# A change to a kernel

A Trainium2 kernel in raw Bass. Each change is traced through the code before it is run; then its result is given, and at the end why.

## The inputs

From the reference program:

~~~python
D_MODEL = 2048
BATCH = 1
SEQ = 1024
DEPTH = 1
HEAD_DIM = 128
N_HEADS = D_MODEL // HEAD_DIM
SB_HEADS = N_HEADS // 2
DSA_HEADS = N_HEADS - SB_HEADS
DSA_KV_HEADS = 2
D_SB = SB_HEADS * HEAD_DIM
D_DSA = DSA_HEADS * HEAD_DIM
D_KV = DSA_KV_HEADS * HEAD_DIM
D_MIX = D_SB + D_DSA
IDX_HEADS = 16
IDX_DIM = 64
TOPK_MAX = 256
ROPE_THETA = 500000.0
ROPE_FRACTION_DIV = 4
Q_BLOCK = 128
EPS = 1e-6
D_IN = 4 * D_SB + 2 * D_DSA + 2 * D_KV + IDX_HEADS * IDX_DIM + IDX_DIM + IDX_HEADS
kernel_name = "hybrid_stickbreak_dsa_block"
_drawn_inputs = setup_inputs
def setup_inputs(seed: int = 0) -> dict:
    key = jax.random.key(seed)
    ks = jax.random.split(key, 8)
    x = jax.random.normal(ks[0], (BATCH, SEQ, D_MODEL), jnp.float32)
    positions = jnp.broadcast_to(jnp.arange(SEQ, dtype=jnp.int32)[None], (BATCH, SEQ))
    norm_g = 1.0 + 0.02 * jax.random.normal(ks[1], (DEPTH, D_MODEL), jnp.float32)
    w_in = jax.random.normal(ks[2], (DEPTH, D_MODEL, D_IN), jnp.float32) * D_MODEL ** -0.5
    sb_out_g = 1.0 + 0.02 * jax.random.normal(ks[3], (DEPTH, D_SB), jnp.float32)
    dsa_out_g = 1.0 + 0.02 * jax.random.normal(ks[4], (DEPTH, D_DSA), jnp.float32)
    w_out = jax.random.normal(ks[5], (DEPTH, D_MIX, D_MODEL), jnp.float32) * D_MIX ** -0.5
    final_g = 1.0 + 0.02 * jax.random.normal(ks[6], (D_MODEL,), jnp.float32)
    return {"x": x, "positions": positions, "norm_g": norm_g, "w_in": w_in,
            "sb_out_g": sb_out_g, "dsa_out_g": dsa_out_g, "w_out": w_out,
            "final_g": final_g}
def setup_inputs(seed=0):
    import zlib
    import numpy as np
    out = dict(_drawn_inputs(seed))
    spreads = {}
    factors = {}
    for name, (base, spread) in spreads.items():
        noise = np.random.default_rng([zlib.crc32(name.encode()), seed]).standard_normal(out[name].shape)
        drawn = base * np.exp(spread * noise) if base else spread * noise
        out[name] = __import__('jax').numpy.asarray(drawn.astype(out[name].dtype))
    for name, factor in factors.items():
        out[name] = (out[name] * factor).astype(out[name].dtype)
    return out
~~~

## The kernel

This version passes the check below. Parts that the changes do not touch are left out, as marked.

~~~python
from contextlib import ExitStack
import numpy as np
import concourse.bass as bass
from concourse import mybir
F32 = mybir.dt.float32
F32R = mybir.dt.float32r
BF16 = mybir.dt.bfloat16
I32 = mybir.dt.int32
ALU = mybir.AluOpType
ACT = mybir.ActivationFunctionType
AX = mybir.AxisListType
ds = bass.ds
P = 128
SEQ = 1024
# ... lines 15 to 20 left out
IDX_HEADS = 16
IDX_DIM = 64
# ... lines 23 to 25 left out
KT = D_MODEL // P
ST = SEQ // P
HALF = SEQ // 2
QUARTER = SEQ // 4
GRAN = 2
KG = KT // GRAN
# ... lines 32 to 38 left out
IDX_BLKS = 1 + IDX_HEADS * IDX_DIM // P
# ... lines 40 to 48 left out
FREE_BLKS = 4
# ... lines 50 to 58 left out
TRIG_BLKS = 3
# ... lines 60 to 67 left out
def normalise(nc, sem, x, norm_g, ident_d, y_hi, y_lo):
    with ExitStack() as ctx:
        sb = lambda name, shape, dt=F32: ctx.enter_context(nc.sbuf_tensor(name, shape, dt))
# ... lines 71 to 74 left out
        sumsq = sb("sumsq", [P, 2])
        root = sb("root", [P, 2])
# ... lines 77 to 79 left out
        turned = [ctx.enter_context(nc.psum_tensor(f"turned{j}", [P, 4, P], F32)) for j in range(4)]
        x_in = [sem("x_in0"), sem("x_in1")]
        g_in, ident_in, eps_set = sem("g_in"), sem("ident_in"), sem("eps_set")
        summed, rooted, inverted, y_made = sem("summed"), sem("rooted"), sem("inverted"), sem("y_made")
        tile_turned, hi_made, lo_made = sem("tile_turned"), sem("hi_made"), sem("lo_made")
        block = ctx.enter_context(nc.Block())
        @block.sync
        def _(sp):
# ... lines 88 to 96 left out
        def _(pool):
            nc.gpsimd.memset(eps[:], EPS).then_inc(eps_set, 1)
        @block.scalar
        def _(act):
            act.wait_ge(eps_set, 1)
            def root_of_mean(i, b):
                t = 2 * i + b
                act.wait_ge(x_in[b], 16 * (i + 1))
                nc.scalar.activation(squares[:], x_sb[b][:], ACT.Square,
                                     accum_out=sumsq[:, b:b + 1]).then_inc(summed, 1)
# ... lines 107 to 124 left out
        def _(dve):
            dve.wait_ge(g_in, 16)
            def make_y(i, b, first):
                t = 2 * i + b
                dve.wait_ge(rooted, t + 1)
                nc.vector.reciprocal(rstd[:, b:b + 1], root[:, b:b + 1]).then_inc(inverted, 1)
# ... lines 131 to 151 left out
        def _(pe):
            pe.wait_ge(ident_in, 16)
            def turn(i, b, first):
                t = 2 * i + b
                pe.wait_ge(y_made, t + 1)
                for j in range(4):
                    if not first:
                        pe.wait_ge(lo_made, 4 * t + j - 3)
                    for k in range(4):
                        mm = nc.tensor.transpose(turned[j][:, k, :],
                                                 y_sb[b][:, (4 * j + k) * P:(4 * j + k + 1) * P], ident[:])
                    mm.then_inc(tile_turned, 1)
# ... lines 164 to 168 left out
def project(nc, sem, w_in, positions, inv_freq, sin_sign, trig, window, ident_d, y_hi, y_lo, proj, sel_bias):
    with ExitStack() as ctx:
        sb = lambda name, shape, dt=F32: ctx.enter_context(nc.sbuf_tensor(name, shape, dt))
        ps = lambda name, shape: ctx.enter_context(nc.psum_tensor(name, shape, F32))
        w_raw = [sb(f"w_raw{g}", [P, KG, P]) for g in range(GRAN)]
# ... lines 174 to 201 left out
        w_loaded = [sem(f"w_loaded{g}") for g in range(GRAN)]
        hi_made, lo_made = sem("w_hi_made"), sem("w_lo_made")
        g0_used, half_done, evacuated, stored = sem("g0_used"), sem("half_done"), sem("evacuated"), sem("stored")
        prep_in, prep_set, k_step, k_rotated, k_ready = sem("prep_in"), sem("prep_set"), sem("k_step"), sem("k_rotated"), sem("k_ready")
        k_hi_made = sem("k_hi_made")
        tile_in, queries_in, q_step, q_rotated = sem("tile_in"), sem("queries_in"), sem("q_step"), sem("q_rotated")
        q_hi_made, q_ready = sem("q_hi_made"), sem("q_ready")
        iw_turned, iw_ready = sem("iw_turned"), sem("iw_ready")
        scored, relued, summed = sem("scored"), sem("relued"), sem("head_summed")
        pos_in, trig_step, sines, table_out = sem("pos_in"), sem("trig_step"), sem("sines"), sem("table_out")
        rot_in, rot_step, rot_made, rot_stored = sem("rot_in"), sem("rot_step"), sem("rot_made"), sem("rot_stored")
        topk_step, bias_made, bias_stored = sem("topk_step"), sem("bias_made"), sem("bias_stored")
# ... lines 214 to 217 left out
        def wait(eng, s, value):
            if not (isinstance(value, int) and value <= 0):
                eng.wait_ge(s, value)
        GROUPS = [(0, 2, HALF), (2, 4, SEQ)]
        assert SEL0 + 2 == HALF // P and SEL0 + 6 == ST
        N_SEL0 = IDX_BLKS + FREE_BLKS
        @block.sync
        def _(sp):
            def load_block(n, first=False):
                for g in range(GRAN):
                    if not first:
                        sp.wait_ge(lo_made, 2 * n + g - 1)
                    sp.dma_start(w_raw[g][:], w_in[n, g]).then_inc(w_loaded[g], 16)
# ... lines 231 to 233 left out
            def load_keys():
                sp.wait_ge(stored, 16 * IDX_BLKS)
# ... lines 236 to 246 left out
                for s in range(4):
                    part = slice(32 * s, 32 * s + 32)
                    cols = slice(QUARTER * s, QUARTER * s + QUARTER)
                    sp.dma_start(rot_table[part], trig.rearrange("f p s -> p f s")[ROWS_DSA, :, cols]).then_inc(prep_in, 16)
# ... lines 251 to 338 left out
        def _(pool):
# ... lines 340 to 344 left out
        def _(act):
            def hi_part(n, g, first=False):
# ... lines 347 to 352 left out
                nc.scalar.activation(w_hi[g][:], w_raw[g][:], ACT.Copy).then_inc(hi_made, 1)
            def evacuate(n, s, first=False):
# ... lines 355 to 357 left out
                nc.scalar.activation(stage[:, s * HALF:(s + 1) * HALF], acc[s][:], ACT.Copy).then_inc(evacuated, 1)
# ... lines 359 to 362 left out
            def query_parts(u, half_no):
                n = 2 * u + half_no
                act.wait_ge(q_rotated, n + 1)
                if half_no == 0:
                    wait(act, scored, IDX_HEADS * u)
# ... lines 368 to 377 left out
            evacuate(0, 0, True)
            for n in range(1, TRIG_BLKS + 1):
                split_and_finish(n)
                evacuate(n, 0)
                if n == TRIG_BLKS - 1:
# ... lines 383 to 394 stand in the diff
                n = N_SEL0 + SEL_BLKS * u
                query_parts(u, 0)
                hi_part(n, 0)
                hi_part(n, 1)
                evacuate(n - 1, 1)
# ... lines 400 to 406 left out
                with act.Fori(1, SEL_BLKS) as j:
                    split_and_finish(n + j)
                    evacuate(n + j, 0)
            for u0, count, keys in GROUPS:
# ... lines 411 to 413 left out
                with act.Fori(u0, u0 + count) as u:
# ... lines 415 to 417 left out
        def _(dve):
# ... lines 419 to 422 left out
            def trig_tables():
# ... lines 424 to 428 left out
                def part(which):
# ... lines 430 to 495 left out
                dve.sem_clear(topk_step)
            lo_part(0, 0)
            lo_part(0, 1)
            trig_ops = trig_tables()
            for n in range(1, TRIG_BLKS + 1):
# ... lines 501 to 512 stand in the diff
                n = N_SEL0 + SEL_BLKS * u
                rotate_queries(u, 0)
                query_lo(u, 0)
                lo_part(n, 0)
                lo_part(n, 1)
                rotate_queries(u, 1)
# ... lines 519 to 526 left out
                with dve.Fori(2, SEL_BLKS) as j:
# ... lines 528 to 542 left out
        def _(pe):
            def project_block(n, first=False, beside=None):
                for s in range(2):
# ... lines 546 to 548 left out
                    for g in range(GRAN):
                        if s == 0:
                            pe.wait_ge(lo_made, 2 * n + g + 1)
                        for k in range(KG):
                            kk = g * KG + k
# ... lines 554 to 557 left out
                            mm = nc.tensor.matmul(acc[s][:], w_lo[g][:, k, :], y_hi[:, kk, cols],
                                                  start=False, stop=kk == KT - 1)
                            if g == 0 and s == 1 and k == KG - 1:
                                mm.then_inc(g0_used, 1)
                            if kk == KT - 1:
                                mm.then_inc(half_done, 1)
                            if beside:
                                beside(KT * s + kk)
            def score(u, step, keys, first):
# ... lines 567 to 582 left out
                for c in range(0, keys, HALF):
                    out = rel[h % 2][:, c:c + HALF]
                    nc.tensor.matmul(out, q_parts[:, h, :], k_hi[:, c:c + HALF], start=True, stop=False)
                    mm = nc.tensor.matmul(out, q_parts[:, h, :], k_lo[:, c:c + HALF], start=False, stop=True)
                mm.then_inc(scored, 1)
            project_block(0, True)
            with pe.Fori(1, N_SEL0) as n:
                project_block(n)
            def selected(u, keys, first):
                n = N_SEL0 + SEL_BLKS * u
                project_block(n, beside=lambda step: score(u, step, keys, first))
                with pe.Fori(1, SEL_BLKS) as j:
                    project_block(n + j)
            for u0, count, keys in GROUPS:
# ... lines 597 to 599 left out
                with pe.Fori(u0, u0 + count) as u:
                    selected(u, keys, False)
LAG = 3
HEADS_PER_PASS = 2
SB, DSA = range(HEADS_PER_PASS)
PASSES = SB_HEADS
assert SB_HEADS == DSA_HEADS
# ... lines 607 to 632 stand in the diff
def groups_of(kind, arg):
    if kind == "turn_v":
        return [0, CH]
    return [0, CH] if arg % ST >= CH else [0]
GROUP_NO = {}
for _, _, kind_, arg_ in IN_TIME:
    if kind_ in ("turn", "turn_v"):
        for j0_ in groups_of(kind_, arg_):
            GROUP_NO[kind_, arg_, j0_] = len(GROUP_NO)
GROUPS_PER_PASS = len(GROUP_NO)
assert GROUPS_PER_PASS % 2 == 0
STAT_NO = {(kind_, arg_): n_ for n_, (_, _, kind_, arg_) in
           enumerate(e for e in IN_TIME if e[2] in ("sumsq", "spread"))}
STATS = len(STAT_NO)
# ... lines 647 to 653 stand in the diff
            yield kind, p, arg
        elif not first:
            yield kind, p - 1, arg
def left_over(p, pe=False):
    for step, _, kind, arg in EVENTS[pe]:
        if step >= UNITS:
            yield kind, p, arg
def attend(nc, sem, proj, mixed_t, head_g, ident_d, strict_d, window, sel_bias):
    half_groups = GROUPS_PER_PASS // 2
    with ExitStack() as ctx:
        sb = lambda name, shape, dt=F32: ctx.enter_context(nc.sbuf_tensor(f"a_{name}", shape, dt))
        ps = lambda name, shape: ctx.enter_context(nc.psum_tensor(f"a_{name}", shape, F32))
        sm = lambda name: sem(f"a_{name}")
        both = range(HEADS_PER_PASS)
        qk = [[sb(f"qk{b}{x}", [P, SEQ]) for x in range(2)] for b in both]
        qk_hi = [[sb(f"qk_hi{b}{x}", [P, SEQ], F32R) for x in range(2)] for b in both]
        qk_lo = [[sb(f"qk_lo{b}{x}", [P, SEQ], F32R) for x in range(2)] for b in both]
        v_t = [sb(f"v_t{b}", [P, SEQ]) for b in both]
        gate = [sb(f"gate{b}", [P, SEQ]) for b in both]
# ... lines 673 to 679 stand in the diff
        newton = sb("newton", [P, ST])
        silu = [sb(f"silu{b}", [P, SEQ]) for b in both]
        squares = [sb(f"squares{c}", [P, HALF]) for c in range(2)]
        ones = sb("ones", [P, 1])
        ident = sb("ident", [P, P])
        g_sb = [sb(f"g{b}", [P, 8]) for b in both]
# ... lines 686 to 693 left out
        tr = [ps(f"tr{r}", [P, CH, P]) for r in range(2)]
        pv = ps("pv", [P, HALF])
        ss = ps("ss", [P, HALF])
        qk_in = [sm(f"qk_in{b}") for b in both]
        v_in = [sm(f"v_in{b}") for b in both]
        gate_in = [sm(f"gate_in{b}") for b in both]
        hi_made = [sm(f"hi_made{b}") for b in both]
        lo_made = [sm(f"lo_made{b}") for b in both]
# ... lines 702 to 708 left out
        copied = [sm(f"copied{r}") for r in range(2)]
        pv_done, pv_read, squared, ss_done, ss_read = sm("pv_done"), sm("pv_read"), sm("squared"), sm("ss_done"), sm("ss_read")
# ... lines 711 to 714 left out
        def wait(eng, s, value):
            if not (isinstance(value, int) and value <= 0):
                eng.wait_ge(s, value)
        def group(p, kind, arg, j0):
            no = GROUP_NO[kind, arg, j0]
            return no % 2, half_groups * p + no // 2 + 1
        def tiles_in(kind, arg, j0):
            return CH if kind == "turn_v" else min(CH, arg % ST + 1 - j0)
        def wait_slot_free(eng, p, u):
            pu, uu = (p, u - RING) if u >= RING else (p - 1, u - RING + UNITS)
            bank, done = group(pu, "turn", uu, groups_of("turn", uu)[-1])
            wait(eng, turned[bank], done)
        def chunk_no(p, b, c):
            return 2 * HEADS_PER_PASS * p + 2 * b + c
        def copy_group(eng, op, bank, p, kind, arg):
            for j0 in groups_of(kind, arg):
                at, done = group(p, kind, arg, j0)
                if at != bank:
                    continue
                n = tiles_in(kind, arg, j0)
                wait(eng, turned[bank], done)
# ... lines 736 to 745 stand in the diff
                p, u = p - 1, u + UNITS
            wait(eng, sems[u // ST], ST * p + u % ST + 1 if not isinstance(p, int) or p >= 0 else 0)
        @block.sync
        def _(sp):
            def load_operands(p, b, kv, first=False):
                n_q, n_k, n_v = ((B_SBQ + p, B_SBK + p, B_SBV + p) if b == SB
# ... lines 752 to 756 left out
                if not first:
                    sp.wait_ge(scored, UNITS * (p - 1) + ST * b + LAG + 1)
                sp.dma_start(v_t[b][:], proj[n_v]).then_inc(v_in[b], 16)
            def load_gate(p, b, first=False):
                if not first:
                    sp.wait_ge(gated, HEADS_PER_PASS * (p - 1) + b + 1)
                sp.dma_start(gate[b][:], proj[(B_SBG, B_DG)[b] + p]).then_inc(gate_in[b], 16)
            def store(p, b):
                sp.wait_ge(mixed, 2 * (HEADS_PER_PASS * p + b + 1))
                sp.dma_start(mixed_t[SB_HEADS * b + p], o[b][:]).then_inc(stored[b], 16)
            load_operands(0, SB, None, True)
# ... lines 768 to 802 left out
        def pool_events(pool, events):
            for kind, p, arg in events:
                if kind == "scores" and arg < ST:
                    r, n = arg % RING, (arg + 1) * P
                    pool.wait_ge(scanned, ST * p + arg + 1)
                    nc.gpsimd.tensor_tensor(w[r][:, 0:n - 1], w[r][:, 0:n - 1], stay[arg % STAY_RING][:, 1:n],
                                            ALU.mult).then_inc(w_ready[SB], 1)
                elif kind == "values":
                    b, c = arg
                    no = chunk_no(p, b, c)
                    part = o[b][:, c * HALF:(c + 1) * HALF]
                    pool.wait_ge(pv_read, no + 1)
                    wait(pool, ss_done, no - 1)
                    nc.gpsimd.tensor_tensor(squares[c][:], part, part, ALU.mult).then_inc(squared, 1)
                elif kind == "root":
                    pool.wait_ge(sigmoided, HEADS_PER_PASS * p + arg + 1)
                    nc.gpsimd.tensor_tensor(silu[arg][:], silu[arg][:], gate[arg][:], ALU.mult).then_inc(gated, 1)
        @block.gpsimd
        def _(pool):
# ... lines 822 to 829 left out
        def _(act):
            def copy(dst, src):
                return nc.scalar.activation(dst, src, ACT.Copy)
            def hi_part(p, b, x):
                if x == 0:
                    act.wait_ge(qk_in[b], 32 * (p + 1))
                    wait(act, scored, UNITS * (p - 1) + ST * (b + 1))
                copy(qk_hi[b][x][:], qk[b][x][:]).then_inc(hi_made[b], 1)
            def run(events):
                for kind, p, arg in events:
                    if kind == "scores":
                        r, n = arg % RING, (arg % ST + 1) * P
                        unit = UNITS * p + arg
                        if arg < ST:
                            act.wait_ge(scored, unit + 1)
                            wait_slot_free(act, p, arg)
                            wait(act, w_ready[SB], ST * p + arg - STAY_RING + 1)
                            nc.scalar.activation(w[r][:, 0:n], sc[arg % 2][:, 0:n], ACT.Sigmoid, scale=SCALE)
                            nc.scalar.activation(stay[arg % STAY_RING][:, 0:n], sc[arg % 2][:, 0:n], ACT.Sigmoid,
                                                 scale=-SCALE).then_inc(sc_read[SB], 1)
                        else:
                            act.wait_ge(sc_read[DSA], ST * p + arg - ST + 1)
                            nc.scalar.activation(w[r][:, 0:n], w[r][:, 0:n], ACT.Exp, bias=low[:, r:r + 1],
# ... lines 853 to 859 stand in the diff
                        no = chunk_no(p, b, c)
                        act.wait_ge(pv_done, no + 1)
                        if c == 0:
                            wait(act, stored[b], 16 * p)
                        copy(o[b][:, c * HALF:(c + 1) * HALF], pv[:]).then_inc(pv_read, 1)
                    elif kind == "root":
                        b = arg
                        act.wait_ge(gate_in[b], 16 * (p + 1))
                        wait(act, mixed, 2 * (HEADS_PER_PASS * (p - 1) + b + 1))
                        nc.scalar.activation(silu[b][:], gate[b][:], ACT.Sigmoid).then_inc(sigmoided, 1)
            for x in range(2):
                hi_part(0, SB, x)
            run(in_order(0, first=True))
            with act.Fori(1, PASSES - 1) as p:
                run(in_order(p))
            run(in_order(PASSES - 1, last=True))
            run(left_over(PASSES - 1))
        @block.vector
        def _(dve):
            def run(events):
                for kind, p, arg in events:
                    r = arg % RING if kind in ("scores", "norm") else None
                    if kind == "scores":
                        n = (arg % ST + 1) * P
                        unit = UNITS * p + arg
                        if arg < ST:
                            dve.wait_ge(sc_read[SB], ST * p + arg + 1)
                            back = stay[arg % STAY_RING][:, 0:n][:, ::-1]
                            nc.vector.tensor_tensor_scan(back, back, back, 1.0, ALU.mult, ALU.bypass).then_inc(scanned, 1)
                        else:
# ... lines 890 to 894 left out
                            nc.vector.tensor_tensor_reduce(
                                out=w[r][:, 0:n], in0=sc[arg % 2][:, 0:n], in1=bias[:, arg % ST, 0:n], scale=-SCALE,
                                scalar=3.0e38, op0=ALU.add, op1=ALU.min, accum_out=low[:, r:r + 1]).then_inc(sc_read[DSA], 1)
                    elif kind == "norm" and arg >= ST:
                        n = (arg % ST + 1) * P
                        unit = ST * p + arg - ST
                        dve.wait_ge(exped, unit + 1)
                        nc.vector.reciprocal(inv[:, r:r + 1], den[:, r:r + 1]).then_inc(inverted, 1)
# ... lines 903 to 909 stand in the diff
                    elif kind == "sumsq":
                        b, c = arg
                        use = STATS * p + STAT_NO[kind, arg]
                        dve.wait_ge(ss_done, use + 1)
                        nc.vector.tensor_scalar(var[b][:, CH * c:CH * c + CH], ss[:, 0:CH], 1.0 / HEAD_DIM, EPS,
                                                ALU.mult, ALU.add).then_inc(ss_read, 1)
                    elif kind == "root":
                        root(p, arg)
                    elif kind == "spread":
                        b, c = arg
                        use = STATS * p + STAT_NO[kind, arg]
                        n = chunk_no(p, b, c)
                        part = o[b][:, c * HALF:(c + 1) * HALF]
                        dve.wait_ge(ss_done, use + 1)
                        nc.vector.scalar_tensor_tensor(part, part, g_sb[b][:, ds(p, 1)], ss[:],
                                                       ALU.mult, ALU.mult).then_inc(ss_read, 1)
                        dve.wait_ge(ss_read, use + 1)
                        dve.wait_ge(gated, HEADS_PER_PASS * p + b + 1)
                        nc.vector.tensor_tensor(part, part, silu[b][:, c * HALF:(c + 1) * HALF],
# ... lines 929 to 933 left out
            def root(p, b):
# ... lines 935 to 941 left out
                dve.wait_ge(ss_read, STATS * p + STAT_NO["sumsq", (b, 1)] + 1)
                link(nc.vector.tensor_scalar(t.bitcast(I32), x.bitcast(I32), 1, None, ALU.logical_shift_right))
                link(nc.vector.tensor_scalar(r.bitcast(I32), t.bitcast(I32), -1.0, float(0x5f3759df), ALU.mult, ALU.add))
                for step in range(3):
                    link(nc.vector.scalar_tensor_tensor(t, r, -0.5, r, ALU.mult, ALU.mult))
                    link(nc.vector.tensor_tensor(t, t, x, ALU.mult))
                    last = nc.vector.scalar_tensor_tensor(r, t, 1.5, r, ALU.add, ALU.mult)
                    if step < 2:
                        link(last)
                last.then_inc(rooted, 1)
# ... lines 952 to 966 left out
        def _(pe):
            def run(events):
                for kind, p, arg in events:
                    if kind == "scores":
# ... lines 971 to 976 left out
                        for c in range(0, keys, HALF):
                            end = max(min(c + HALF, keys), c + MIN_COLS)
                            masked = b == SB and c + HALF >= keys
# ... lines 980 to 983 left out
                            mm = nc.tensor.matmul(out, q_hi[:, rows], k_lo[:, c:end], start=False, stop=not masked)
                            if masked:
                                mm = nc.tensor.matmul(sc[arg % 2][:, i * P:keys], ident16[:], strict[:],
                                                      start=False, stop=True)
                        mm.then_inc(scored, 1)
                    elif kind in ("turn", "turn_v"):
# ... lines 990 to 993 left out
                            src = v_t[arg]
                            pe.wait_ge(v_in[arg], 16 * (p + 1))
                        for j0 in groups_of(kind, arg):
                            bank, done = group(p, kind, arg, j0)
                            wait(pe, copied[bank], done - 1)
# ... lines 999 to 1017 stand in the diff
                        wait(pe, ss_read, STATS * p + STAT_NO[kind, arg])
                        for j in range(CH):
                            mm = nc.tensor.matmul(ss[:, j:j + 1], squares[c][:, j * P:(j + 1) * P], ones[:],
                                                  start=True, stop=True)
                        mm.then_inc(ss_done, 1)
                    elif kind == "spread":
                        b, c = arg
                        pe.wait_ge(rooted, HEADS_PER_PASS * p + b + 1)
                        wait(pe, ss_read, STATS * p + STAT_NO[kind, arg])
                        for j in range(CH):
                            i = CH * c + j
                            mm = nc.tensor.matmul(ss[:, j * P:(j + 1) * P], rstd[b][:, i:i + 1].broadcast_to([P, P]),
                                                  ident[:], start=True, stop=True)
                        mm.then_inc(ss_done, 1)
# ... lines 1032 to 1034 left out
            run(in_order(0, first=True, pe=True))
            with pe.Fori(1, PASSES - 1) as p:
                run(in_order(p, pe=True))
            run(in_order(PASSES - 1, last=True, pe=True))
            run(left_over(PASSES - 1, pe=True))
def output(nc, sem, mixed_t, w_out, x, final_g, out):
# ... lines 1041 to 1047 stand in the diff
        m_raw = sb("m_raw", [P, KT, HALF])
        m_hi = sb("m_hi", [P, KT, HALF], F32R)
        m_lo = sb("m_lo", [P, KT, HALF], F32R)
        w_raw = [sb(f"wo_raw{r}", [P, HALF]) for r in range(WR)]
        w_hi = [sb(f"wo_hi{r}", [P, HALF], F32R) for r in range(WR)]
        w_lo = [sb(f"wo_lo{r}", [P, HALF], F32R) for r in range(WR)]
        x2 = sb("x2", [P, ST, D_MODEL])
        g_sb = sb("final_g_sb", [P, D_MODEL])
        squares = sb("squares_o", [P, HT, HALF], BF16)
        eps = sb("eps_o", [P, 1])
        parts = sb("parts", [P, ST, NC])
# ... lines 1059 to 1065 stand in the diff
        k_done, added, squared = sem("k_done"), sem("added"), sem("o_squared")
        totalled, rooted, scaled, fin_step, stored = sem("totalled"), sem("o_rooted"), sem("o_scaled"), sem("o_fin_step"), sem("o_stored")
        block = ctx.enter_context(nc.Block())
        STEPS = KT - 1 + HT
        def k_used(it, k):
# ... lines 1071 to 1091 stand in the diff
            with sp.Fori(1, NC) as c:
                load_w(NC + c, c)
        @block.gpsimd
        def _(pool):
            nc.gpsimd.memset(eps[:], EPS).then_inc(eps_set, 1)
            pool.wait_ge(w_lo_made, KT // 2)
            for t in range(HT):
# ... lines 1099 to 1106 stand in the diff
            for t in range(ST):
                pool.wait_ge(scaled, t + 1)
                pool.dma_start(out[t * P:(t + 1) * P, :], x2[:, t, :]).then_inc(stored, 16)
            pool.wait_ge(stored, 16 * ST)
        @block.scalar
# ... lines 1112 to 1119 stand in the diff
            def w_part(it, k, first=False):
                r = k % WR
                act.wait_ge(w_in[r], 16 * ((KT // WR) * it + k // WR + 1))
                if not (first and k < WR):
                    act.wait_ge(k_done, k_used(it, k - WR))
                nc.scalar.activation(w_hi[r][:], w_raw[r][:], ACT.Copy).then_inc(w_hi_made, 1)
            def square(it, h, c):
                for t in range(HT):
# ... lines 1128 to 1130 left out
                    nc.scalar.activation(squares[:, t, :], x2[:, HT * h + t, ds(c * HALF, HALF)], ACT.Square,
                                         accum_out=parts[:, HT * h + t, ds(c, 1)]).then_inc(squared, 1)
            def root(h):
# ... lines 1134 to 1137 left out
            def chunk(it, h, c):
                for k in range(KT):
                    w_part(it, k)
                    if k == WR - 1:
# ... lines 1142 to 1167 left out
        def _(dve):
# ... lines 1169 to 1172 left out
            def w_part(it, k):
                r = k % WR
                dve.wait_ge(w_hi_made, KT * it + k + 1)
                nc.vector.tensor_tensor(w_lo[r][:], w_raw[r][:], w_hi[r][:].bitcast(F32),
                                        ALU.subtract).then_inc(w_lo_made, 1)
            def add(it, h, c):
                dve.wait_ge(x_in, 16 * HT * (h + 1))
                for t in range(HT):
                    dve.wait_ge(k_done, STEPS * it + KT + t)
                    part = x2[:, HT * h + t, ds(c * HALF, HALF)]
                    nc.vector.tensor_tensor(part, acc[t][:], part, ALU.add).then_inc(added, 1)
# ... lines 1184 to 1204 left out
            def chunk(it, h, c):
# ... lines 1206 to 1237 left out
        def _(pe):
            def chunk(it, h, c0, first=False):
                for k in range(KT):
                    r = k % WR
                    pe.wait_ge(w_lo_made, KT * it + k + 1)
                    if c0:
                        pe.wait_ge(m_lo_made, KT * h + k + 1)
                    for t in range(HT):
# ... lines 1246 to 1250 left out
                        mm = nc.tensor.matmul(acc[t][:], m_lo[:, k, rows], w_hi[r][:], start=False, stop=k == KT - 1)
                        if k == KT - 1 or t == HT - 1:
                            mm.then_inc(k_done, 1)
# ... lines 1254 to 1257 left out
def hybrid_block(nc, x, positions, norm_g, w_in, head_g, w_out, final_g, inv_freq, sin_sign, ident, strict,
# ... lines 1259 to 1262 left out
    mixed_t = nc.dram_tensor("mixed_t", [KT, P, SEQ], F32, kind="Internal").ap()
    with ExitStack() as ctx:
        sem = lambda name: ctx.enter_context(nc.semaphore(name))
        with ExitStack() as held:
            y_hi = held.enter_context(nc.sbuf_tensor("y_hi", [P, KT, SEQ], F32R))
            y_lo = held.enter_context(nc.sbuf_tensor("y_lo", [P, KT, SEQ], F32R))
            normalise(nc, sem, x, norm_g, ident, y_hi, y_lo)
            project(nc, sem, w_in, positions, inv_freq, sin_sign, trig, window, ident, y_hi, y_lo, proj, sel_bias)
        attend(nc, sem, proj, mixed_t, head_g, ident, strict, window, sel_bias)
        output(nc, sem, mixed_t, w_out, x, final_g, out)
# ... lines 1273 to 1309 left out
~~~

## The check

Each version is built for the chip and then run in the instruction-level simulator with its race detector on. The run must end, and the outputs must be finite and agree with the reference within bounds. A version can fail by a data race, a semaphore race, a deadlock, NaN or inf, wrong values, a read of memory that it has not written, or a refusal by the build. The simulator fills memory that was never written with NaN and refuses most reads of bytes that still belong to an earlier tile. The race detector takes semaphore waits and drains, with what follows from them, as order. Queue order serves between TensorE's matmuls and transposes, except in the row-tile case below; on another engine it does not order a compute instruction's write after an earlier compute instruction's read, whatever the distance. It also counts as data races, when nothing orders them, two engines on one PSUM bank and 32-partition quadrant, reads included; two matmuls from different row tiles of one tiling mode into one bank and quadrant; and two Pool instructions in which different Q7 cores both read or both write the same 16 partitions, the cores being counted from each operand's start partition. A wait on an engine's compute instruction covers its earlier compute instructions. Most reads of SBUF or PSUM bytes last written under another tensor's name are refused, padding included.

## Change 1, to the kernel above

~~~diff
--- before.py
+++ after.py
@@ -383,12 +383,12 @@
                     act.wait_ge(trig_step, 8)
                     nc.scalar.activation(turns[:], angle[:], ACT.Sin).then_inc(sines, 1)
                     nc.scalar.activation(half_sin, angle[:], ACT.Sin, scale=0.5).then_inc(sines, 1)
-            with act.Fori(TRIG_BLKS + 1, IDX_BLKS + 1) as n:
+            with act.Fori(TRIG_BLKS + 1, IDX_BLKS + 2) as n:
                 split_and_finish(n)
                 evacuate(n, 0)
             act.wait_ge(k_rotated, 1)
             nc.scalar.activation(k_hi[:], work[:], ACT.Copy).then_inc(k_hi_made, 1)
-            with act.Fori(IDX_BLKS + 1, N_SEL0) as n:
+            with act.Fori(IDX_BLKS + 2, N_SEL0) as n:
                 split_and_finish(n)
                 evacuate(n, 0)
             def selected(u, keys, first):
@@ -501,12 +501,12 @@
                 lo_part(n, 0)
                 lo_part(n, 1)
                 trig_ops(n - 1)
-            with dve.Fori(TRIG_BLKS + 1, IDX_BLKS + 1) as n:
+            with dve.Fori(TRIG_BLKS + 1, IDX_BLKS + 2) as n:
                 lo_part(n, 0)
                 lo_part(n, 1)
             rotate_keys()
             split_keys()
-            with dve.Fori(IDX_BLKS + 1, N_SEL0) as n:
+            with dve.Fori(IDX_BLKS + 2, N_SEL0) as n:
                 lo_part(n, 0)
                 lo_part(n, 1)
             def selected(u, keys, first):
@@ -607,26 +607,32 @@
 UNITS = HEADS_PER_PASS * ST
 RING = 8
 STAY_RING = 4
-SPLITS = [(13, SB, 0), (14, SB, 1), (5, DSA, 0), (6, DSA, 1)]
+VALUE_PARTS = [[range(0, 2), range(2, 4)], [range(0, 4), range(4, 8)]]
+R_SC, R_HI, R_LO, D_LO = 1, 7, 7, 1
+SSQ, SPREAD, ROOT = [3, 2], [7, 8], 4
+SPLITS = [(10, SB, 0), (11, SB, 1), (1, DSA, 0), (3, DSA, 1)]
 SCALE = HEAD_DIM ** -0.5
 MIN_COLS = 256
 CH = HALF // P
 def events_of_pass(pe):
     ev = []
     for u in range(UNITS):
-        ev.append((u, 1 if pe else 5, "scores", u))
+        ev.append((u, R_SC if pe else 5, "scores", u))
         ev.append((u + 2, 0, "norm", u))
         ev.append((u + LAG, 2, "turn", u))
     for b in range(HEADS_PER_PASS):
         ev.append((ST * b + LAG - 1, 4, "turn_v", b))
         for c in range(2):
             last = ST * b + CH * c + CH - 1
-            ev.append((last + LAG + 1, 3 if pe else 6, "values", (b, c)))
-            ev.append((last + LAG + 4 - c, 7, "sumsq", (b, c)))
-            ev.append((ST * b + ST - 1 + LAG + 5 + 2 * c, 9, "spread", (b, c)))
-        ev.append((ST * b + ST - 1 + LAG + 3, 8, "root", b))
+            for part in range(len(VALUE_PARTS[c])):
+                ev.append((last + LAG + 1 + part, 3, "value_part", (b, c, part)))
+            ev.append((last + LAG + len(VALUE_PARTS[c]), 6, "values", (b, c)))
+            ev.append((last + LAG + len(VALUE_PARTS[c]) + SSQ[c], 7, "sumsq", (b, c)))
+            ev.append((ST * b + ST - 1 + LAG + SPREAD[c], 9, "spread", (b, c)))
+        ev.append((ST * b + ST - 1 + LAG + ROOT, 8, "root", b))
     for step, b, operand in SPLITS:
-        ev.append((step, 4, "split", (b, operand)))
+        ev.append((step, R_HI, "split_hi", (b, operand)))
+        ev.append((step + D_LO, R_LO, "split_lo", (b, operand)))
     return sorted(ev, key=lambda e: (e[0] % UNITS, e[1], -e[0]))
 EVENTS = {pe: events_of_pass(pe) for pe in (False, True)}
 IN_TIME = sorted(EVENTS[True], key=lambda e: e[:2])
@@ -647,7 +653,7 @@
 ROOT_STEPS = 10
 def in_order(p, first=False, last=False, pe=False):
     for step, _, kind, arg in EVENTS[pe]:
-        if kind == "split" and arg[0] == SB:
+        if kind in ("split_hi", "split_lo") and arg[0] == SB:
             if not last:
                 yield kind, p + 1, arg
         elif step < UNITS:
@@ -673,7 +679,7 @@
         v = [sb(f"v{b}", [P, ST, P]) for b in both]
         w = [sb(f"w{r}", [P, SEQ]) for r in range(RING)]
         stay = [sb(f"stay{r}", [P, SEQ]) for r in range(STAY_RING)]
-        w_t = [sb(f"w_t{c}", [P, ST, HALF]) for c in range(2)]
+        w_t = [[sb(f"w_t{b}{c}", [P, CH * (c + 1), HALF]) for c in range(2)] for b in both]
         o = [sb(f"o{b}", [P, SEQ]) for b in both]
         var = [sb(f"var{b}", [P, ST]) for b in both]
         rstd = [sb(f"rstd{b}", [P, ST]) for b in both]
@@ -736,10 +742,10 @@
                 if kind == "turn_v":
                     dst = v[arg][:, j0:j0 + n, :]
                 else:
-                    chunk = arg // CH
-                    wait(eng, pv_done, 2 * HEADS_PER_PASS * p + chunk - 1)
+                    b, c = divmod(arg // CH, 2)
+                    wait(eng, pv_done, chunk_no(p - 1, b, c) + 1)
                     c0 = arg % CH * P
-                    dst = w_t[chunk % 2][:, j0:j0 + n, c0:c0 + P]
+                    dst = w_t[b][c][:, j0:j0 + n, c0:c0 + P]
                 op(dst, tr[bank][:, 0:n, :]).then_inc(copied[bank], 1)
         def wait_units(eng, sems, p, u):
             if u < 0:
@@ -853,7 +859,7 @@
                                                  scale=-1.0, accum_out=den[:, r:r + 1]).then_inc(exped, 1)
                     elif kind in ("turn", "turn_v"):
                         copy_group(act, copy, 0, p, kind, arg)
-                    elif kind == "split":
+                    elif kind == "split_hi":
                         hi_part(p, *arg)
                     elif kind == "values":
                         b, c = arg
@@ -903,7 +909,7 @@
                         dve.wait_ge(inverted, unit + 1)
                         nc.vector.tensor_scalar(w[r][:, 0:n], w[r][:, 0:n], inv[:, r:r + 1], None,
                                                 ALU.mult).then_inc(w_ready[DSA], 1)
-                    elif kind == "split":
+                    elif kind == "split_lo":
                         lo_part(p, *arg)
                     elif kind in ("turn", "turn_v"):
                         copy_group(dve, nc.vector.tensor_copy, 1, p, kind, arg)
@@ -999,19 +1005,21 @@
                             for j in range(j0, j0 + tiles_in(kind, arg, j0)):
                                 mm = nc.tensor.transpose(tr[bank][:, j - j0, :], src[:, j * P:(j + 1) * P], ident[:])
                             mm.then_inc(turned[bank], 1)
-                    elif kind == "values":
-                        b, c = arg
+                    elif kind == "value_part":
+                        b, c, part = arg
                         last = ST * b + CH * c + CH - 1
                         newest = GROUP_NO["turn", last, groups_of("turn", last)[-1]]
-                        for no in (newest, newest - 1):
-                            pe.wait_ge(copied[no % 2], half_groups * p + no // 2 + 1)
-                        wait(pe, pv_read, chunk_no(p, b, c))
+                        if part == 0:
+                            for no in (newest, newest - 1):
+                                pe.wait_ge(copied[no % 2], half_groups * p + no // 2 + 1)
+                            wait(pe, pv_read, chunk_no(p, b, c))
                         tiles = CH * c + CH
-                        for j in range(tiles):
+                        for j in VALUE_PARTS[c][part]:
                             c0 = max(0, j - CH * c) * P
-                            mm = nc.tensor.matmul(pv[:, c0:HALF], v[b][:, j, :], w_t[c][:, j, c0:HALF],
+                            mm = nc.tensor.matmul(pv[:, c0:HALF], v[b][:, j, :], w_t[b][c][:, j, c0:HALF],
                                                   start=j == 0, stop=j == tiles - 1)
-                        mm.then_inc(pv_done, 1)
+                        if j == tiles - 1:
+                            mm.then_inc(pv_done, 1)
                     elif kind == "sumsq":
                         b, c = arg
                         pe.wait_ge(squared, chunk_no(p, b, c) + 1)
@@ -1041,7 +1049,7 @@
     NC = D_MODEL // HALF
     HT = ST // 2
     WR = 4
-    RAW = 4
+    LOADS = [0, 1, 2, 4, 8, 12, KT]
     FIRST_ADD = WR - 1
     with ExitStack() as ctx:
         sb = lambda name, shape, dt=F32: ctx.enter_context(nc.sbuf_tensor(name, shape, dt))
@@ -1059,7 +1067,7 @@
         total = sb("total", [P, ST])
         stat = [sb(f"stat{t}", [P, 8]) for t in range(ST)]
         acc = [ctx.enter_context(nc.psum_tensor(f"oacc{t}", [P, HALF], F32)) for t in range(HT)]
-        m_in = [[sem(f"m_in{h}_{k}") for k in range(KT // RAW)] for h in range(2)]
+        m_in = [[sem(f"m_in{h}_{k}") for k in LOADS[:-1]] for h in range(2)]
         x_in, g_in, eps_set = sem("x_in"), sem("fg_in"), sem("eps_o_set")
         w_in = [sem(f"wo_in{r}") for r in range(WR)]
         m_hi_made, m_lo_made, w_hi_made, w_lo_made = sem("m_hi_made"), sem("m_lo_made"), sem("wo_hi_made"), sem("wo_lo_made")
@@ -1071,21 +1079,22 @@
             if k < 0:
                 return k_used(it - 1, KT + k)
             return STEPS * it + (STEPS if k == KT - 1 else k + 1)
-        def load_m_tiles(eng, h, k):
-            eng.dma_start(m_raw[:, k:k + RAW, :],
-                          mixed_t[k:k + RAW, :, h * HALF:(h + 1) * HALF].rearrange("k p s -> p k s")).then_inc(m_in[h][k // RAW], 16)
+        def load_m_tiles(eng, h, n):
+            k0, k1 = LOADS[n:n + 2]
+            eng.dma_start(m_raw[:, k0:k1, :],
+                          mixed_t[k0:k1, :, h * HALF:(h + 1) * HALF].rearrange("k p s -> p k s")).then_inc(m_in[h][n], 16)
         @block.sync
         def _(sp):
             def load_w(it, c):
                 for k in range(KT):
                     sp.wait_ge(w_lo_made, KT * it + k - WR + 1)
                     sp.dma_start(w_raw[k % WR][:], w_out[c, k]).then_inc(w_in[k % WR], 16)
-            for k in range(0, KT, RAW):
-                load_m_tiles(sp, 0, k)
-                for kk in range(k, k + RAW):
-                    if kk >= WR:
-                        sp.wait_ge(w_lo_made, kk - WR + 1)
-                    sp.dma_start(w_raw[kk % WR][:], w_out[0, kk]).then_inc(w_in[kk % WR], 16)
+            for k in range(KT):
+                if k in LOADS:
+                    load_m_tiles(sp, 0, LOADS.index(k))
+                if k >= WR:
+                    sp.wait_ge(w_lo_made, k - WR + 1)
+                sp.dma_start(w_raw[k % WR][:], w_out[0, k]).then_inc(w_in[k % WR], 16)
             with sp.Fori(1, NC) as c:
                 load_w(c, c)
             load_w(NC, 0)
@@ -1099,8 +1108,8 @@
                 pool.dma_start(x2[:, t, :], x[t * P:(t + 1) * P, :]).then_inc(x_in, 16)
             pool.dma_start(g_sb[:], final_g.partition_broadcast(P)).then_inc(g_in, 16)
             pool.wait_ge(m_lo_made, KT)
-            for k in range(0, KT, RAW):
-                load_m_tiles(pool, 1, k)
+            for n in range(len(LOADS) - 1):
+                load_m_tiles(pool, 1, n)
             pool.wait_ge(x_in, 16 * HT)
             for t in range(HT, ST):
                 pool.dma_start(x2[:, t, :], x[t * P:(t + 1) * P, :]).then_inc(x_in, 16)
@@ -1112,8 +1121,8 @@
         def _(act):
             act.wait_ge(eps_set, 1)
             def m_part(h, k):
-                if k % RAW == 0:
-                    act.wait_ge(m_in[h][k // RAW], 16)
+                if k in LOADS:
+                    act.wait_ge(m_in[h][LOADS.index(k)], 16)
                 if h:
                     act.wait_ge(k_done, k_used(NC - 1, k))
                 nc.scalar.activation(m_hi[:, k, :], m_raw[:, k, :], ACT.Copy).then_inc(m_hi_made, 1)
~~~

### Trace

1. The hunks in order.
 - `project`, ACT and DVE: loop split moves from `IDX_BLKS + 1` to `IDX_BLKS + 2`. It touches `w_raw`, `w_hi`, `w_lo`, `k_hi`, `k_rotated`.
 - Schedule constants: `VALUE_PARTS`, `SSQ`, `SPREAD`, `ROOT`; `split` becomes `split_hi` and `split_lo`; `values` on PE becomes `value_part`.
 - `in_order`: the SB filter takes both new split names.
 - `w_t`: two tiles become four, indexed by head and chunk, with 4 or 8 rows.
 - `copy_group`: wait on `pv_done` and destination change.
 - ACT, DVE: event names. PE: value matmuls in two parts, one `pv_done` at the end.
 - `output`: `RAW` becomes `LOADS`; `m_in` grows from 8 to 12 semaphores; SP, Pool and ACT use it.

2. Project loops. `IDX_BLKS = 1 + 16*64//128 = 9`, `N_SEL0 = 9 + 4 = 13`. ACT and DVE ran blocks 4..9, keys, then 10..12; now 4..10, keys, then 11..12. Every block still occurs once, so the `lo_made` and `hi_made` counts stay. Do the keys still get their data? `load_keys` waits `stored` for nine blocks (0..8); evacuation of block 8's second half belongs to block 9, which precedes the keys. Could block 10 now need the keys? It needs SP's load of block 10. Whether SP waits for something of the rotation before it is in lines 251 to 338, left out. The printed wait in `load_keys` asks only for stored blocks, so no cycle follows from it.

3. Event times, with UNITS 16, LAG 3, ST 8, CH 4. `last` is 3, 7, 11, 15.
 - `value_part`: 7,8; 11,12; 15,16; 19,20.
 - `values` (ACT, Pool): 8, 12, 16, 20, each in the step of its second part.
 - `sumsq`: 11, 14, 19, 22. `root`: 14, 22. `spread`: 17, 18, 25, 26.
 Nothing reaches 32, so the single `p - 1` shift in `in_order` is enough.

4. Statistics order in `ss`. `STAT_NO` from time order: sumsq(0,0)=0, sumsq(0,1)=1, spread(0,0)=2, spread(0,1)=3, sumsq(1,0)=4, sumsq(1,1)=5, spread(1,0)=6, spread(1,1)=7. Does the folded loop keep that order? Modulo 16, a middle trip runs steps 1, 2, 3, 6, 9, 10 for pass p-1 (uses 2..7), then 11 and 14 for pass p (uses 0, 1). Spread(1,1) at 26 lands on step 10, just before the next sumsq(0,0) at 11. PE's `wait(pe, ss_read, STATS * p + STAT_NO[kind, arg])` is met by the use before it. The order holds by one step.

5. `w_t` bounds. For c=0, `arg % ST` is at most 3, there is one group and n at most 4: inside four rows. For c=1, groups 0 and 4 fill up to eight rows. The matmul reads `w_t[b][c][:, j, c0:HALF]` with j in 0..3 or 0..7; row j and columns from `c0` are written by units j and later. Every element read was written under the same name.

6. `w_t` reuse. `wait(eng, pv_done, chunk_no(p - 1, b, c) + 1)`: for p=0 the values are -3..0 and are skipped. For p=1, b=0, c=0 it is 1, the completion of chunk 0, the last reader of that tile. For p=1, b=1, c=1 it is 4, chunk 3. That chunk ends at step 4 of the pass, and the writes begin at step 15. Both the race and the cycle close here.

7. Value parts on PE. Only part 0 waits for the copies and `pv_read`. Part 1 of a c=1 chunk reads rows 4..7: are they covered? `newest` is the final group of unit `last`, `newest - 1` the other bank's latest; both waits precede part 0 and cover every earlier copy on both engines, and part 1 follows in PE order. For b=1,c=0 part 0 is step 15, part 1 is step 16 with `p - 1`; the last pass gets it from `left_over`. `start=j == 0` and `stop` stay on the ends. Between the parts PE writes `tr`, `sc` and `ss`, other tensors than `pv`. The Trainium skill's PSUM page says a first-matmul flag clears bits only in its own bank and quadrants, so the open group survives.
 The variable `j` ends at 1 or 3, or 3 or 7; `j == tiles - 1` is true only for part 1. One `pv_done` per chunk, as before.

8. `v[b]` reuse: `turn_v` for b=0 at step 2 comes after parts at 11, 12 of the pass before; b=1 at step 10 comes after 19, 20 (steps 3, 4). The copies wait for transposes queued behind those matmuls.

9. `squares[c]` on Pool. `wait(pool, ss_done, no - 1)`: for no=4 this asks 3, yet chunk 2's sumsq is the fifth `ss_done`. Is it a race? Pool also waits `pv_read` 5; ACT gave that after `pv_done` 5, which PE issues at step 8, behind sumsq(1,0) at step 3. For no=5 the value matmuls end at step 12, behind sumsq(1,1) at step 6. For no=2 the wait for 1 names chunk 0's own sumsq. Ordered.

10. Splits. ACT SB hi at 10 and 11 for p+1 waits `scored >= 16p + 8`, met at step 7. DSA hi at 1 and 3 waits `scored >= 16p`, met at step 15 before. DVE lo at 11, 12, 2, 4 follows each hi. PE needs SB at step 0 and DSA at step 8. In the last pass the filter drops both SB kinds.

11. The risk is SP's order, since ACT now needs `qk_in[DSA]` at step 1 rather than 5. If SP stored (p-1, SB) before loading DSA of pass p, `mixed` would come from spread at step 2, while PE's `turn_v(0)` at step 2 waits for an ACT copy of step 2, behind the blocked split: a cycle. SP's sequence is in lines 768 to 802, left out. The printed loads allow the DSA load much earlier: its `v_t` needs only unit 11 of the pass before. Open, not a finding.

12. SBUF in `attend`. `w_t` goes from 32 KiB to 8+16+8+16 = 48 KiB. Printed large tiles per partition: qk 16384, hi 16384, lo 16384, `v_t` 8192, gate 8192, v 8192, w 32768, stay 16384, `w_t` 49152, o 8192, silu 8192, squares 4096: 192512 bytes. Small printed ones add about 740. The usable size is about 212800. The `bias` tile, indexed as eight rows of up to 1024, is left out: at two bytes 16384, giving about 209700 and fitting; at four bytes it would not. The shapes `CH * (c + 1)` rather than ST save 16 KiB, and only that makes the two-byte case fit. The dtype is unseen.

13. `output`. LOADS pairs are 0-1, 1-2, 2-4, 4-8, 8-12, 12-16, covering 16 tiles once. ACT waits at k = 0, 1, 2, 4, 8, 12, each with the semaphore of its load; k=3 is covered by k=2's. Each semaphore gets 16 once. SP loads w tile k≥4 after `w_lo_made >= k - 3`, which needs only earlier m and w tiles. Pool's second half still follows `m_lo_made >= KT`. Four more semaphores are a small growth.

14. Weighing. No printed line gives a race or a wrong count. The riskiest new access is the write into `w_t[b][c]`, closed by `wait(eng, pv_done, chunk_no(p - 1, b, c) + 1)`. Remaining doubts are the unseen SP order (a deadlock) and the space of `bias` (a refusal). The forecast is that the version passes.

Verdict before the run: it passes the check (chance of passing: 75 in 100).

### Result

The version passed the check.

## Why change 1 passed

A near version deadlocked:

~~~text
DeadlockException: Deadlock detected!
simulate(): machine quiescent with 30 timeline(s) still parked — deadlock:
  core 0 I-3351: parked on SemWait { wait: SyncWait { sync_type: semaphore, id: 161, ant_name: Some("a_scored"), wait_mode: sem_ge_reg, wait_value: None, wait_reg: Some("SP_tmp_3348") }, receive_overhead_ns: 0 }
  core 0 I-3586: parked on SemWait { wait: SyncWait { sync_type: semaphore, id: 175, ant_name: Some("a_pv_read"), wait_mode: sem_ge_reg, wait_value: None, wait_reg: Some("Pool_tmp_3583") }, receive_overhead_ns: 8 }
[cut]
~~~

From that version to this one (the hunks that bear on the fault; 11 others are left out):

~~~diff
--- before.py
+++ after.py
@@ -608,8 +608,8 @@
 RING = 8
 STAY_RING = 4
-VALUE_PARTS = [[range(0, 2), range(2, 4)], [range(0, 3), range(3, 6), range(6, 8)]]
-R_SC, R_HI, R_LO, D_LO = 1, 4, 1, 1
-SSQ, SPREAD, ROOT = [2, 2], [7, 9], 5
-SPLITS = [(12, SB, 0), (13, SB, 1), (4, DSA, 0), (5, DSA, 1)]
+VALUE_PARTS = [[range(0, 2), range(2, 4)], [range(0, 4), range(4, 8)]]
+R_SC, R_HI, R_LO, D_LO = 1, 7, 7, 1
+SSQ, SPREAD, ROOT = [3, 2], [7, 8], 4
+SPLITS = [(10, SB, 0), (11, SB, 1), (1, DSA, 0), (3, DSA, 1)]
 SCALE = HEAD_DIM ** -0.5
 MIN_COLS = 256
~~~

The place that could most easily break is the shared tile `ss` across the pass boundary. The constants `SSQ, SPREAD, ROOT = [3, 2], [7, 8], 4` put spread (1, 1) at time 26, which folds to step 10, and sumsq (0, 0) at step 11. PE therefore issues pass p-1's last `ss` use before pass p's first one, whose `wait(pe, ss_read, STATS * p + STAT_NO[kind, arg])` asks for 8p.

In the near version, `[2, 2], [7, 9], 5` with two value parts for c=0 (three for c=1) gives sumsq (0, 0) at 10 and spread (1, 1) at 27, which folds to step 11. In pass 1, PE meets the sumsq first and waits for `ss_read` 8. Only 7 can have come: two in pass 0, then steps 1, 2, 3, 7 and 9. The eighth belongs to a spread behind that wait on the same queue, so the cycle is closed.

With PE stopped, `a_scored` and `a_pv_read` stop too. The SP and Pool parks in the message are likely consequences; its printed part does not name PE's wait. The deciding rule comes from the code: a queue executes its waits in order, and `STAT_NO` follows unfolded time while the loop body follows `e[0] % UNITS`.

On a chip. No chip run of this version is shown, and a pass in the simulator leaves that open.

The trace in hindsight. The forecast was right. Step 4 decided it: it folded the times and found "The order holds by one step", which is exactly the margin that the near version lost. Step 14 ranked the `w_t[b][c]` write above it. The pass settles step 11's open doubt about a cycle through SP's left-out sequence, and step 12's doubt about whether the unseen `bias` fits. Step 2 rested on left-out lines for the block that evacuates the second half of block 8 and for SP's key sequence.

To carry over. When event times of a software-pipelined pass move, fold each time modulo the pass length and check that the users of one shared buffer keep the order of the use numbers that their waits count, above all last use of one pass against first use of the next.
